# A change to a kernel

A Trainium2 kernel in raw Bass. Each change is traced through the code before it is run; then its result is given, and at the end why.

## The inputs

From the reference program:

~~~python
D_MODEL = 1024
BATCH = 1
SEQ = 256
DEPTH = 1
N_DIFF_HEADS = 8
DIFF_HEAD_DIM = 64
DIFF_V_DIM = 2 * DIFF_HEAD_DIM
DIFF_WIDTH = N_DIFF_HEADS * DIFF_V_DIM
POOL_WINDOWS = (2, 4, 8, 16)
N_POOL_GROUPS = len(POOL_WINDOWS)
POOL_GROUP_DIM = 128
POOL_WIDTH = N_POOL_GROUPS * POOL_GROUP_DIM
N_BRANCHES = 2
IN_COLS = 3 * DIFF_WIDTH + POOL_WIDTH + N_BRANCHES * D_MODEL
ROPE_THETA = 500000.0
ROT_DIM = DIFF_HEAD_DIM // 4
Q_BLOCK = 128
N_EXPERTS = 32
TOP_K = 4
D_FF_EXPERT = D_MODEL
SWIGLU_ALPHA = 1.702
SWIGLU_LIMIT = 7.0
NORM_EPS = 1e-6
SUBLN_EPS = 1e-5
N_MOD = 6
NEG_BIG = -1e30
kernel_name = "hybrid_diffattn_pool_moe_block"
_drawn_inputs = setup_inputs
def setup_inputs(seed: int = 0) -> dict:
    key = jax.random.key(seed)
    ks = jax.random.split(key, 26)
    L, D, E, F = DEPTH, D_MODEL, N_EXPERTS, D_FF_EXPERT
    def nrm(k, shape, s):
        return jax.random.normal(k, shape, jnp.float32) * s
    x = nrm(ks[0], (BATCH, SEQ, D), 1.0)
    c = nrm(ks[1], (BATCH, D), 1.0)
    positions = (jax.random.randint(ks[2], (BATCH, 1), 0, 1024) + jnp.arange(SEQ)[None, :]).astype(jnp.int32)
    return {
        "x": x,
        "c": c,
        "positions": positions,
        "w_ada": nrm(ks[3], (L, D, N_MOD * D), D ** -0.5),
        "b_ada": nrm(ks[4], (L, N_MOD * D), 0.01),
        "g_pre_mix": 1.0 + nrm(ks[5], (L, D), 0.05),
        "w_in": nrm(ks[6], (L, D, IN_COLS), D ** -0.5),
        "lambda_q1": nrm(ks[7], (L, DIFF_HEAD_DIM), 0.1),
        "lambda_k1": nrm(ks[8], (L, DIFF_HEAD_DIM), 0.1),
        "lambda_q2": nrm(ks[9], (L, DIFF_HEAD_DIM), 0.1),
        "lambda_k2": nrm(ks[10], (L, DIFF_HEAD_DIM), 0.1),
        "g_subln": 1.0 + nrm(ks[11], (L, DIFF_V_DIM), 0.05),
        "w_pool": nrm(ks[12], (L, N_POOL_GROUPS, POOL_GROUP_DIM, POOL_GROUP_DIM), POOL_GROUP_DIM ** -0.5),
        "pool_scale": 1.0 + nrm(ks[13], (L, POOL_WIDTH), 0.1),
        "w_proj_a": nrm(ks[14], (L, DIFF_WIDTH, D), DIFF_WIDTH ** -0.5),
        "w_proj_b": nrm(ks[15], (L, POOL_WIDTH, D), POOL_WIDTH ** -0.5),
        "w_out": nrm(ks[16], (L, D, D), D ** -0.5),
        "g_post_mix": 1.0 + nrm(ks[17], (L, D), 0.05),
        "g_pre_ffn": 1.0 + nrm(ks[18], (L, D), 0.05),
        "w_router": nrm(ks[19], (L, D, E), D ** -0.5),
        "b_router": nrm(ks[20], (L, E), 0.01),
        "w_exp1": nrm(ks[21], (L, E, D, 2 * F), D ** -0.5),
        "b_exp1": nrm(ks[22], (L, E, 2 * F), 0.01),
        "w_exp2": nrm(ks[23], (L, E, F, D), F ** -0.5),
        "b_exp2": nrm(ks[24], (L, E, D), 0.01),
        "g_post_ffn": 1.0 + nrm(ks[25], (L, D), 0.05),
    }
def setup_inputs(seed=0):
    import zlib
    import numpy as np
    out = dict(_drawn_inputs(seed))
    spreads = {}
    factors = {'lambda_k1': 64.832,
     'lambda_q2': 3.535,
     'lambda_k2': 12.501,
     'b_router': 3.191,
     'b_exp1': 8.0,
     'b_exp2': 8.0,
     'lambda_q1': 18.384}
    for name, (base, spread) in spreads.items():
        noise = np.random.default_rng([zlib.crc32(name.encode()), seed]).standard_normal(out[name].shape)
        drawn = base * np.exp(spread * noise) if base else spread * noise
        out[name] = __import__('jax').numpy.asarray(drawn.astype(out[name].dtype))
    for name, factor in factors.items():
        out[name] = (out[name] * factor).astype(out[name].dtype)
    return out
~~~

## The kernel

This version passes the check below. Parts that the changes do not touch are left out, as marked.

~~~python
from contextlib import ExitStack
import numpy as np
import concourse.bass as bass
from concourse import mybir
F32 = mybir.dt.float32
I32 = mybir.dt.int32
F32R = mybir.dt.float32r
BF16 = mybir.dt.bfloat16
ALU = mybir.AluOpType
ACT = mybir.ActivationFunctionType
AX = mybir.AxisListType
P = 128
D = 1024
T = 256
NT = T // P
KD = D // P
H = 8
DH = 64
DV = 2 * DH
NG = 4
POOL_W = NG * P
WINDOWS = (2, 4, 8, 16)
ROT = DH // 4
HALF = ROT // 2
THETA = 500000.0
E = 32
TOPK = 4
FF = 1024
FB = FF // P
ALPHA = 1.702
LIMIT = 7.0
EPS = 1e-6
SUB_EPS = 1e-5
LAM_INIT = 0.2
SCALE = DH ** -0.5
BIG = 1e30
IN_COLS = 3 * D + POOL_W + 2 * D
PI = float(np.float32(np.pi))
SLOTS = 128
MAX_ROUNDS = T // SLOTS
assert MAX_ROUNDS == 2
ITEMS = E + TOPK * T // SLOTS + 1
COLS = 512
NSLOT = 4
RAW_SLOTS = 3
SLOT = KD * COLS
C_IDENT = 0
C_MASK = C_IDENT + P
C_TRI = C_MASK + 2 * P
C_IOTA = C_TRI + P
C_FREQ = C_IOTA + P
C_COLS = C_FREQ + HALF
def shape_constants():
    t = np.arange(P)
    c = np.zeros((P, C_COLS), np.float32)
    c[:, C_IDENT:C_IDENT + P] = np.eye(P)
    c[:, C_MASK + P:C_MASK + 2 * P] = np.where(t[None, :] <= t[:, None], 0.0, -BIG)
    c[:, C_TRI:C_TRI + P] = t[:, None] < t[None, :]
    c[:, C_IOTA:C_IOTA + P] = t[None, :]
    c[:, C_FREQ:C_FREQ + HALF] = np.float32(THETA) ** (-np.arange(HALF, dtype=np.float32) * np.float32(2.0 / ROT))
    return c
def pool_bands():
    s, q = np.arange(T)[:, None], np.arange(T)[None, :]
    bands = np.zeros((P, NT, NG, T), np.float32)
    for g, w in enumerate(WINDOWS):
        band = ((s <= q) & (s > q - w)) / np.minimum(q + 1, w) - (s == q)
        for tt in range(NT):
            bands[:, tt, g] = band[tt * P:(tt + 1) * P]
    return bands
ADA_COLS = [0, 1, 2, 3]
# ... lines 71 to 73 left out
N_IN = IN_COLS // COLS
CHUNKS = ([("ada", b) for b in ADA_COLS] + [("in", b) for b in range(N_IN)]
          + [("ada", b) for b in ADA_GATE1 + ADA_COLS2 + ADA_GATE2]
          + [("pa", 0), ("pa", 1), ("pb", 0), ("out", 0), ("out", 1)])
NPRE = len(CHUNKS)
W1_CHUNKS = 4
W2_CHUNKS = 2
CH = W1_CHUNKS + W2_CHUNKS
KH = KD // 2
HALF_CHUNK = KH * COLS
HI_RING, LO_RING = 4, 3
HALVES = 2 * CH
PARTS = 3
Z_EARLY = 7
FILLS = ([(("in", b), tt) for b in range(Z_EARLY, N_IN) for tt in range(NT)]
         + [(("ada", b), None) for b in ADA_GATE1 + ADA_COLS2 + ADA_GATE2])
FILL_CHUNKS = {c for c, _ in FILLS}
FILL_LAST = {c: f for f, (c, _) in enumerate(FILLS)}
FILL_ACT = NT * (N_IN - Z_EARLY)
UNITS = H * NT
assert len(FILLS) == UNITS
R_BADA, R_C = 0, 48
R_GPM, R_GPF = R_C + KD, R_C + 2 * KD
R_PS = R_C + 3 * KD
R_GSUB = R_PS + NG
R_ALL = R_GSUB + 1
SENTINEL = -3.0e38
TAKEN = -3.3e38
def turn_parts():
    rest, parts = 2 * np.pi, []
    for bits in (10, 10, 24):
        scale = 2.0 ** (bits - 1 - np.floor(np.log2(rest)))
        parts.append(float(np.float32(np.floor(rest * scale) / scale)))
        rest -= parts[-1]
    return parts
TURN_PARTS = turn_parts()
def block_kernel(nc, A, out):
    w_ada, w_in = A["w_ada"][0], A["w_in"][0]
    w1, w2 = A["w_exp1"][0], A["w_exp2"][0]
    with ExitStack() as ctx:
        def sb(name, shape, dt=F32):
            return ctx.enter_context(nc.sbuf_tensor(name, shape, dt))
        def sem(name):
            return ctx.enter_context(nc.semaphore(name))
# ... lines 118 to 120 left out
        gt = sb("gt", [P, 2, D])
        ones = sb("ones", [P, P])
        st = sb("st", [P, 16])
        root = sb("root", [P, 3, NT * H])
# ... lines 125 to 145 left out
        def pre(name, shape, dt=F32):
            return before.enter_context(nc.sbuf_tensor(name, shape, dt))
# ... lines 148 to 168 left out
            lams = pre("lams", [P, 4, DH])
            lam = pre("lam", [P, 4])
            sm = pre("sm", [P, 2, 2, T])
            out_ss = pre("out_ss", [P, 2 * NT])
            nbias = pre("nbias", [P, 2, 2])
            rsum = pre("rsum", [P, 2, 2])
            rinv = pre("rinv", [P, 2, 2])
            attT = pre("attT", [P, 2, NT, P])
            ss_h = pre("ss_h", [P, NT, H])
            wr = pre("wr", [P, KD, E])
            br = pre("br", [P, E])
            top8 = pre("top8", [P, NT, 8])
            repl = pre("repl", [P, NT, E + 8])
            negtop = pre("negtop", [P, NT])
            wsum = pre("wsum", [P, NT])
        w_hi = sb("w_hi", [P, HI_RING, HALF_CHUNK], F32R)
        w_lo = sb("w_lo", [P, LO_RING, HALF_CHUNK], F32R)
        xe_hi = sb("xe_hi", [P, KD, SLOTS], F32R)
        xe_lo = sb("xe_lo", [P, KD, SLOTS], F32R)
        act_t = sb("act_t", [P, FF])
        aT_hi = sb("aT_hi", [P, FB, SLOTS], F32R)
        aT_lo = sb("aT_lo", [P, FB, SLOTS], F32R)
        zg = sb("zg", [P, COLS // 2])
        zu = sb("zu", [P, COLS // 2])
        sg = sb("sg", [P, COLS // 2])
        ye_hi = sb("ye_hi", [P, D], F32R)
        ye_lo = sb("ye_lo", [P, D], F32R)
        selT = sb("selT", [P, T], F32R)
        wslot = sb("wslot", [P, 1])
        ps = [ctx.enter_context(nc.psum_tensor(f"ps{b}", [P, COLS], F32)) for b in range(4)]
        ps_s = [ctx.enter_context(nc.psum_tensor(f"pss{b}", [P, 2, COLS], F32)) for b in range(2)]
        def bank(b):
            return ps[b - 4][:, :] if b >= 4 else ps_s[b // 2][:, b % 2, :]
        qk_flat = qk[:, :, :].rearrange("p a b -> p (a b)")
        xn = qk_flat[:, 0:NT * D].rearrange("p (a b) -> p a b", a=NT)
        o = xn
        mixed = xn
        mg = qk_flat[:, NT * D:2 * NT * D].rearrange("p (a b) -> p a b", a=NT)
        h2 = mg
        gpost = mg
        qkT_flat = qkT[:, :, :].rearrange("p a b -> p (a b)")
        squares = qkT_flat[:, 0:2 * NT * COLS].rearrange("p (a b) -> p a b", a=2 * NT)
        oT = qkT[:, 0:KD, :]
        g_flat = gates[:, :, :].rearrange("p a b -> p (a b)")
        dT = g_flat[:, 0:NG * T].rearrange("p (g t) -> p g t", g=NG)
        b1raw = v[:, :, :].rearrange("p a b -> p (a b)")[0:PARTS * E, :]
        wpool = g_flat[:, 1536:2048].rearrange("p (g d) -> p g d", g=NG)
        bands = g_flat[:, 2048:4096].rearrange("p (a g t) -> p a g t", a=NT, g=NG)
        yT = u[:, :, :].rearrange("p a b -> p (a b)").rearrange("p (g t) -> p g t", g=NG)
        b2 = g_flat[0:E, 3072:4096]
        y_sb = ring[:, 0, 0:NT * D].rearrange("p (a b) -> p a b", a=NT)
        y_junk = ring[:, 1, 0:D]
        ident = consts[:, C_IDENT:C_IDENT + P]
        def raw_chunk(j):
            return ring[:, j % RAW_SLOTS, :]
        chunk_loaded = [sem(f"chunk{j}_loaded") for j in range(CH)]
        slot_loaded = [sem(f"slot{s}_loaded") for s in range(NSLOT)]
        rows_loaded = sem("rows_loaded")
# ... lines 227 to 284 left out
        ex_ready = sem("ex_ready")
        comb_ready = sem("comb_ready")
        comb_turned = sem("comb_turned")
        combT_ready = sem("combT_ready")
        places_done = sem("places_done")
        items_ready = sem("items_ready")
        rounds_ready = sem("rounds_ready")
        rounds_summed = sem("rounds_summed")
        before_ready = sem("before_ready")
        before_done = sem("before_done")
        tables_ready = sem("tables_ready")
        pool_step = sem("pool_step")
        half_done = sem("half_done")
        hi_ready = sem("hi_ready")
        lo_ready = sem("lo_ready")
        l1_used = sem("l1_used")
        gate_ready = sem("gate_ready")
        sig_ready = sem("sig_ready")
        a_ready = sem("a_ready")
        a_turned = sem("a_turned")
        aT_hi_ready = sem("aT_hi_ready")
        aT_lo_ready = sem("aT_lo_ready")
        gathered = sem("gathered")
        xe_hi_ready = sem("xe_hi_ready")
        xe_lo_ready = sem("xe_lo_ready")
        onehot_ready = sem("onehot_ready")
        sel_turned = sem("sel_turned")
        sel_ready = sem("sel_ready")
        ye_hi_ready = sem("ye_hi_ready")
        ye_lo_ready = sem("ye_lo_ready")
        y_done = sem("y_done")
        y_squared = sem("y_squared")
        dve_step = sem("dve_step")
        prel_ready = sem("prel_ready")
        y_ready = sem("y_ready")
        g_act_ready = sem("g_act_ready")
        b1_ready = sem("b1_ready")
        stored = sem("stored")
        block = ctx.enter_context(nc.Block())
        @block.sync
        def _(sp):
            def source(kind, b):
                if kind == "ada":
                    return w_ada[:, b * COLS:(b + 1) * COLS].rearrange("(k p) n -> p k n", p=P)
                if kind == "in":
                    return w_in[:, b * COLS:(b + 1) * COLS].rearrange("(k p) n -> p k n", p=P)
                if kind == "pa":
                    return A["w_proj_a"][0][:, b * COLS:(b + 1) * COLS].rearrange("(k p) n -> p k n", p=P)
                if kind == "pb":
                    return A["w_proj_b"][0].rearrange("(k p) n -> p k n", p=P)
                return A["w_out"][0][:, b * COLS:(b + 1) * COLS].rearrange("(k p) n -> p k n", p=P)
            def wait_used(n):
                kind, b = CHUNKS[n]
                if kind == "ada" and b in ADA_COLS:
                    sp.wait_ge(mod_done, b + 1)
                elif kind == "in" and b < Z_EARLY:
                    sp.wait_ge(z_done, NT * (b + 1))
                elif (kind, b) in FILL_CHUNKS:
                    sp.wait_ge(fill_done, FILL_LAST[(kind, b)] + 1)
# ... lines 344 to 349 left out
            def load_expert(e, j):
                if j < W1_CHUNKS:
                    src = w1[bass.ds(e, 1), :, j * COLS:(j + 1) * COLS]
                else:
                    src = w2[bass.ds(e, 1), :, (j - W1_CHUNKS) * COLS:(j - W1_CHUNKS + 1) * COLS]
                sp.dma_start(raw_chunk(j).rearrange("p (k n) -> p k n", n=COLS), src.rearrange("a (k p) n -> p (a k) n", p=P)).then_inc(chunk_loaded[j], 16)
            for dst, src in (
# ... lines 357 to 365 left out
            def load(n):
                kind, b = CHUNKS[n]
                if n >= NSLOT:
                    wait_used(n - NSLOT)
                shape = KD if kind != "pb" else NG
                dst = ring[:, n % NSLOT, :].rearrange("p (k n) -> p k n", k=shape)
                sp.dma_start(dst, source(kind, b)).then_inc(slot_loaded[n % NSLOT], 16)
# ... lines 373 to 405 left out
            sp.wait_ge(items_ready, 1)
            last_item = sp.value_load(last_i[0:1, 0:1], min_val=E - 1, max_val=ITEMS - 2)
            with sp.Fori(0, last_item) as n:
                e = sp.value_load(item_e_i[0:1, bass.ds(n + 1, 1)], min_val=0, max_val=E - 1)
                for j in range(CH):
# ... lines 411 to 417 left out
        def _(pe):
            def chunk(n, k=KD):
                return ring[:, n % NSLOT, :].rearrange("p (k n) -> p k n", k=k)
            def wait_chunk(n):
                pe.wait_ge(slot_loaded[n % NSLOT], 16 * (n // NSLOT + 1))
            def turn(src, done, group, b):
                for kk in range(2):
                    for tt in range(NT):
                        at = kk * T + tt * P
                        last = nc.tensor.transpose(bank(b)[:, at:at + P],
                                                   src[:, tt, (2 * group + kk) * P:(2 * group + kk + 1) * P], ident)
                last.then_inc(done, 1)
            def product(dst, lhs, rhs, k_tiles):
                for k in range(k_tiles):
                    last = nc.tensor.matmul(dst, lhs(k), rhs(k), start=(k == 0), stop=(k == k_tiles - 1))
                return last
            def modulation(n, dst):
                return product(dst, lambda k: silu_rep[:, k, :], lambda k: chunk(n)[:, k, :], KD)
# ... lines 436 to 472 left out
            def scores(i):
                h, tt = i // NT, i % NT
                n = (tt + 1) * P
                if i >= 2:
                    pe.wait_ge(scores_copied, i - 1)
                for c in range(2):
                    last = nc.tensor.matmul(ps_s[i % 2][:, c, 0:n], qkT[c * DH:(c + 1) * DH, h, tt * P:(tt + 1) * P],
                                            qkT[c * DH:(c + 1) * DH, H + h, 0:n], start=True, stop=True)
                last.then_inc(scores_done, 1)
# ... lines 482 to 494 left out
            def turn_probs(i):
                pe.wait_ge(att_ready, i + 1)
                if i >= 1:
                    pe.wait_ge(attT_ready, i)
                for kb in range(i % NT + 1):
                    last = nc.tensor.transpose(bank(4)[:, kb * P:(kb + 1) * P], sm[:, i % 2, 0, kb * P:(kb + 1) * P],
                                               ident)
                last.then_inc(att_turned, 1)
            def values(i):
                h, tt = i // NT, i % NT
                pe.wait_ge(attT_ready, i + 1)
                if i >= 1:
                    pe.wait_ge(o_copied, i)
                product(bank(5)[:, 0:DV], lambda kb: attT[:, i % 2, kb, :], lambda kb: v[:, kb, h * DV:(h + 1) * DV],
                        tt + 1).then_inc(pv_done, 1)
# ... lines 510 to 566 left out
            product(bank(5)[:, 0:E], lambda s: tri, lambda s: mask[:, 0, :], 1)
            product(bank(5)[:, E:2 * E], lambda s: (ones[:, :], tri)[s], lambda s: mask[:, s, :], 2)
            product(bank(5)[0:E, 2 * E:2 * E + 1], lambda s: mask[:, s, :], lambda s: ones[:, 0:1], NT
                    ).then_inc(places_done, 1)
            pe.wait_ge(rounds_ready, 1)
            nc.tensor.matmul(bank(4)[0:E, 4 * E:4 * E + 1], tri[0:E, 0:E], rounds[:, :], start=True, stop=True
                             ).then_inc(rounds_summed, 1)
            pe.wait_ge(before_ready, 1)
            nc.tensor.matmul(bank(5)[:, 4 * E:4 * E + 2 * ITEMS + 1], ones[0:E, :], before_n[:, :], start=True, stop=True
                             ).then_inc(before_done, 1)
            def gather(count, half):
                pe.wait_ge(onehot_ready, count)
                for kk in range(KH):
                    k = half * KH + kk
                    for part in range(PARTS):
                        for tt in range(NT):
                            last = nc.tensor.matmul(bank(6 + half)[:, kk * SLOTS:(kk + 1) * SLOTS],
                                                    hp[:, part, tt, k * P:(k + 1) * P], onehot[:, tt, :],
                                                    start=(part == 0 and tt == 0), stop=(part == PARTS - 1 and tt == NT - 1))
                last.then_inc(gathered, 1)
            def chunk_product(j, n, hi, lo, e):
                dst = bank(4 + j % 2)[:, :]
                if j < W1_CHUNKS:
                    nc.tensor.matmul(dst, pick[:, bass.ds(e, 1), :].rearrange("p a t -> p (a t)"),
                                     b1p[:, j * COLS:(j + 1) * COLS], start=True, stop=False)
                for half in range(2):
                    unit = 2 * j + half
                    pe.wait_ge(lo_ready, n * HALVES + (unit + 1))
                    if half and j == W1_CHUNKS:
                        pe.wait_ge(aT_hi_ready, n * 2 + 2)
                        pe.wait_ge(aT_lo_ready, n * 2 + 2)
                    for kk in range(KH):
                        k = half * KH + kk
                        w_h = w_hi[:, unit % HI_RING, kk * COLS:(kk + 1) * COLS]
                        w_l = w_lo[:, unit % LO_RING, kk * COLS:(kk + 1) * COLS]
                        nc.tensor.matmul(dst, hi[:, k, :], w_h, start=(k == 0 and j >= W1_CHUNKS), stop=False)
                        nc.tensor.matmul(dst, hi[:, k, :], w_l, start=False, stop=False)
                        last = nc.tensor.matmul(dst, lo[:, k, :], w_h, start=False, stop=(k == KD - 1))
                    last.then_inc(half_done, 1)
            def turn_activations(j, n):
                pe.wait_ge(a_ready, n * W1_CHUNKS + (j + 1))
                for f in range(2 * j, 2 * j + 2):
                    last = nc.tensor.transpose(bank(6 + j // 2)[:, (f % 4) * SLOTS:(f % 4 + 1) * SLOTS],
                                               act_t[:, f * P:(f + 1) * P], ident)
                if j % 2:
                    last.then_inc(a_turned, 1)
            def scatter(last_one):
                for i in range(2 * NT):
                    tt, half = i // 2, i % 2
                    for part in (ye_hi, ye_lo):
                        last = nc.tensor.matmul(bank(i)[:, :], selT[:, tt * P:(tt + 1) * P],
                                                part[:, half * COLS:(half + 1) * COLS], start=False,
                                                stop=last_one and part is ye_lo, skip_group_check=True)
                if last_one:
                    last.then_inc(y_done, 1)
            pe.wait_ge(comb_ready, 1)
            for tt in range(NT):
                last = nc.tensor.transpose(bank(4)[0:E, tt * P:(tt + 1) * P], comb[:, tt, :], ident)
            last.then_inc(comb_turned, 1)
            for half in range(2):
                gather(1, half)
            pe.wait_ge(combT_ready, 1)
            pe.wait_ge(b2_loaded, 16)
            pe.wait_ge(h2_ready, 4)
            for i in range(2 * NT):
                tt, half = i // 2, i % 2
                nc.tensor.matmul(bank(i)[:, :], combT[:, tt * P:(tt + 1) * P],
                                 b2[:, half * COLS:(half + 1) * COLS], start=True, stop=False, skip_group_check=True)
            pe.wait_ge(items_ready, 1)
            pe.wait_ge(tables_ready, 1)
            last_item = pe.value_load(last_i[0:1, 0:1], min_val=E - 1, max_val=ITEMS - 2)
            def item(n, ahead):
                e = pe.value_load(item_e_i[0:1, bass.ds(n, 1)], min_val=0, max_val=E - 1)
                pe.wait_ge(xe_hi_ready, n * 2 + 2)
                pe.wait_ge(xe_lo_ready, n * 2 + 2)
                for j in range(W1_CHUNKS):
                    if j < 2:
                        pe.wait_ge(ye_lo_ready, n * 2 + (j + 1))
                    else:
                        pe.wait_ge(l1_used, n * W1_CHUNKS + (j - 1))
                    chunk_product(j, n, xe_hi, xe_lo, e)
                    if j == 1:
                        pe.wait_ge(sel_ready, n + 1)
                        scatter(False)
                        for tt in range(NT):
                            nc.tensor.matmul(bank(7)[:, tt * P:(tt + 1) * P], onehot[:, tt, :], ident_b[:, :],
                                             start=True, stop=True)
                        for part in range(PARTS):
                            for tt in range(NT):
                                last = nc.tensor.matmul(bank(7)[:, T:T + 1], onehot[:, tt, :], cp[:, tt, part, bass.ds(e, 1)],
                                                        start=(part == 0 and tt == 0),
                                                        stop=(part == PARTS - 1 and tt == NT - 1))
                        last.then_inc(sel_turned, 1)
                    if j >= 1:
                        if j == 3:
                            pe.wait_ge(sel_ready, n + 2)
                        turn_activations(j - 1, n)
                if ahead:
                    pe.wait_ge(aT_hi_ready, n * 2 + 1)
                    pe.wait_ge(aT_lo_ready, n * 2 + 1)
                    gather(n + 2, 0)
                turn_activations(3, n)
                for j in range(W1_CHUNKS, CH):
                    pe.wait_ge(l1_used, n * W1_CHUNKS + (j - 1))
                    if j == W1_CHUNKS:
                        pe.wait_ge(aT_hi_ready, n * 2 + 1)
                        pe.wait_ge(aT_lo_ready, n * 2 + 1)
                    chunk_product(j, n, aT_hi, aT_lo, e)
                    if ahead and j == W1_CHUNKS:
                        gather(n + 2, 1)
            with pe.Fori(0, last_item) as n:
                item(n, True)
            item(last_item, False)
            pe.wait_ge(ye_lo_ready, last_item * 2 + 4)
            pe.wait_ge(sel_ready, last_item + 2)
            scatter(True)
        @block.scalar
        def _(act):
            def copy(dst, src):
                return nc.scalar.activation(dst, src, ACT.Copy)
            act.wait_ge(cols_ready, 1)
            nc.scalar.activation(sig_c[:, :], colsT[:, R_C:R_C + KD], ACT.Sigmoid).then_inc(csig_ready, 1)
            act.wait_ge(ang_ready, 1)
            nc.scalar.activation(cs[:, :, :, :], ang[:, 0:2, :, :], ACT.Sin).then_inc(trig_ready, 1)
            for i in range(Z_EARLY * NT):
                b, tt = i // NT, i % NT
                act.wait_ge(z_done, i + 1)
                if i == 4 * NT:
                    act.wait_ge(b1_ready, 1)
                if i == 0:
                    act.wait_ge(x_turned, 4)
                dst = (qk[:, tt, b * COLS:(b + 1) * COLS] if b < 4 else
                       v[:, tt, (b - 4) * COLS:(b - 3) * COLS] if b < 6 else u[:, tt, :])
                copy(dst, bank(i % 4)[:, :]).then_inc(z_copied, 1)
            for j in range(8):
                act.wait_ge(qk_turned, j + 1)
                copy(qkT[:, 2 * j:2 * j + 2, :], bank(4 + j % 4)[:, :]).then_inc(qkT_ready, 1)
            for r, gain in enumerate(("g_post_mix", "g_post_ffn")):
                act.dma_start(gpost[:, r, :], A[gain].broadcast_to((P, D))).then_inc(gpost_loaded, 16)
            for j in range(2):
                act.wait_ge(pool_done, j + 1)
                copy(dT[:, 2 * j:2 * j + 2, :], bank(j)[:, :]).then_inc(pool_copied, 1)
            act.wait_ge(lam_sums, 1)
            nc.scalar.activation(lam[:, 2:4], lam[:, 0:2], ACT.Exp).then_inc(lam_exp, 1)
            def exponents(i):
                n = (i % NT + 1) * P
                act.wait_ge(bias_ready, i + 1)
                for c in range(2):
                    last = nc.scalar.activation(sm[:, i % 2, c, 0:n], sm[:, i % 2, c, 0:n], ACT.Exp,
                                                bias=nbias[:, i % 2, c:c + 1], scale=SCALE,
                                                accum_out=rsum[:, i % 2, c:c + 1])
                    last.then_inc(exp_ready, 1)
            for i in range(UNITS + 2):
                if i < UNITS:
                    exponents(i)
                if i < FILL_ACT:
                    b, tt = FILLS[i][0][1] - Z_EARLY, FILLS[i][1]
                    act.wait_ge(fill_done, i + 1)
                    copy(gates[:, tt, b * COLS:(b + 1) * COLS], bank(6 + i % 2)[:, :]).then_inc(fill_act, 1)
                if 1 <= i <= UNITS:
                    j = i - 1
                    n = j % NT + 1
                    act.wait_ge(att_turned, j + 1)
                    if j >= 2:
                        act.wait_ge(pv_done, j - 1)
                    copy(attT[:, j % 2, 0:n, :], bank(4)[:, 0:n * P]).then_inc(attT_ready, 1)
                if i >= 2:
                    j = i - 2
                    h, tt = j // NT, j % NT
                    act.wait_ge(pv_done, j + 1)
                    nc.scalar.activation(o_sq[:, j % 2, :], bank(5)[:, 0:DV], ACT.Square,
                                         accum_out=ss_h[:, tt, h:h + 1])
                    copy(o[:, tt, h * DV:(h + 1) * DV], bank(5)[:, 0:DV]).then_inc(o_copied, 1)
            for tt in range(NT):
                nc.scalar.activation(gates[:, tt, :], gates[:, tt, :], ACT.Sigmoid).then_inc(gates_ready, 1)
            for j in range(4):
                act.wait_ge(o_turned, j + 1)
                nc.scalar.activation(oT[:, 2 * j:2 * j + 2, :], bank(4 + j)[:, :], ACT.Copy,
                                     scale=gsub[:, 0:1]).then_inc(oT_ready, 1)
            for j in range(4):
                act.wait_ge(m_turned, j + 1)
                copy(hT[:, 2 * j:2 * j + 2, :], bank(4 + j)[:, :]).then_inc(mT_ready, 1)
            for i in range(2 * NT):
                act.wait_ge(out_done, i + 1)
                nc.scalar.activation(squares[:, i, :], bank(i)[:, :], ACT.Square,
                                     accum_out=out_ss[:, i:i + 1]).then_inc(out_squared, 1)
            for j in range(4):
                act.wait_ge(h2_back, j + 1)
                copy(hp[:, 0, :, 2 * j * P:(2 * j + 2) * P], bank(j)[:, :].rearrange("p (t c) -> p t c", t=NT)
                     ).then_inc(h2_part1, 1)
            act.wait_ge(mg_ready, 2 * NT)
# ... lines 758 to 762 left out
            act.wait_ge(comb_turned, 1)
            copy(combT[:, :], bank(4)[0:E, 0:T]).then_inc(combT_ready, 1)
            def rounded_weights(unit, n):
                j, half = unit // 2, unit % 2
                if half == 0:
                    if j < CH:
                        act.wait_ge(chunk_loaded[j], n * 16 + 16)
                    else:
                        act.wait_ge(chunk_loaded[j - CH], n * 16 + 32)
                if unit >= HI_RING:
                    act.wait_ge(half_done, n * HALVES + (unit - HI_RING + 1))
                nc.scalar.activation(w_hi[:, unit % HI_RING, :],
                                     raw_chunk(j)[:, half * HALF_CHUNK:(half + 1) * HALF_CHUNK],
                                     ACT.Copy).then_inc(hi_ready, 1)
            def rounded_tokens(count, half):
                act.wait_ge(gathered, count)
                copy(xe_hi[:, half * KH:(half + 1) * KH, :], bank(6 + half)[:, :]).then_inc(xe_hi_ready, 1)
            for unit in range(3):
                rounded_weights(unit, 0)
            for half in range(2):
                rounded_tokens(half + 1, half)
            for unit in range(3, 5):
                rounded_weights(unit, 0)
            act.wait_ge(items_ready, 1)
            last_item = act.value_load(last_i[0:1, 0:1], min_val=E - 1, max_val=ITEMS - 2)
            def item(n, ahead):
                def sigmoid(j):
                    act.wait_ge(gate_ready, n * W1_CHUNKS + (j + 1))
                    nc.scalar.activation(sg[:, :], zg[:, :], ACT.Sigmoid, scale=ALPHA).then_inc(sig_ready, 1)
                def weights(unit):
                    if ahead or unit < HALVES:
                        rounded_weights(unit, n)
                for j in range(CH):
                    if j == 3:
                        sigmoid(j)
                    weights(2 * j + 5)
                    if j < 3:
                        sigmoid(j)
                    if j == 1:
                        act.wait_ge(sel_turned, n + 1)
                        copy(wslot[:, :], bank(7)[:, T:T + 1])
                        copy(selT[:, :], bank(7)[:, 0:T]).then_inc(sel_ready, 1)
                        act.wait_ge(sel_ready, n + 2)
                    if j == 2:
                        act.wait_ge(a_turned, n * 2 + 1)
                        copy(aT_hi[:, 0:FB // 2, :], bank(6)[:, :]).then_inc(aT_hi_ready, 1)
                    if j == 3:
                        if ahead:
                            rounded_tokens(n * 2 + 3, 0)
                        act.wait_ge(a_turned, n * 2 + 2)
                        copy(aT_hi[:, FB // 2:FB, :], bank(7)[:, :]).then_inc(aT_hi_ready, 1)
                    if j >= W1_CHUNKS:
                        half = j - W1_CHUNKS
                        act.wait_ge(half_done, n * HALVES + (2 * j + 2))
                        nc.scalar.activation(ye_hi[:, half * COLS:(half + 1) * COLS], bank(4 + half)[:, :], ACT.Copy,
                                             scale=wslot[:, 0:1]).then_inc(ye_hi_ready, 1)
                    if ahead and j == W1_CHUNKS:
                        rounded_tokens(n * 2 + 4, 1)
                    weights(2 * j + 6)
            with act.Fori(0, last_item) as n:
                item(n, True)
            item(last_item, False)
            act.wait_ge(y_done, 1)
            for tt in range(NT):
                nc.scalar.activation(y_junk, ps_s[tt][:, :, :].rearrange("p a b -> p (a b)"), ACT.Square,
                                     accum_out=st[:, 6 + tt:7 + tt]).then_inc(y_squared, 1)
                act.wait_ge(y_squared, tt + 1)
        @block.vector
        def _(dve):
            steps = [0]
            def step(ins):
                steps[0] += 1
                ins.then_inc(dve_step, 1)
                dve.wait_ge(dve_step, steps[0])
            def inverse_rms(ss, width, eps):
                n = int(np.prod(ss.shape[1:]))
                v_, r_, t_ = (root[:, k, 0:n] for k in range(3))
                step(nc.vector.tensor_scalar(v_, ss, 1.0 / width, eps, ALU.mult, ALU.add))
                step(nc.vector.tensor_scalar(t_.bitcast(I32), v_.bitcast(I32), 1, None, ALU.logical_shift_right))
                step(nc.vector.tensor_scalar(r_.bitcast(I32), t_.bitcast(I32), -1.0, float(0x5F3759DF),
                                             ALU.mult, ALU.add))
                step(nc.vector.tensor_scalar(v_, v_, -0.5, None, ALU.mult))
                for dst in (r_, r_, ss):
                    step(nc.vector.tensor_tensor(t_, r_, r_, ALU.mult))
                    step(nc.vector.tensor_tensor(t_, t_, v_, ALU.mult))
                    step(nc.vector.scalar_tensor_tensor(dst, t_, 1.5, r_, ALU.add, ALU.mult))
            def rms(src, at):
                for tt in range(NT):
                    step(nc.vector.tensor_tensor_reduce(junk[:, :], src[:, tt, :], src[:, tt, :], 1.0, 0.0,
                                                        ALU.mult, ALU.add, st[:, at + tt:at + tt + 1]))
                inverse_rms(st[:, at:at + NT], D, EPS)
# ... lines 854 to 871 left out
            ROUND = 1.5 * 2.0 ** 23
# ... lines 873 to 882 left out
            def modulation(at, cols, bias, gain):
                step(nc.vector.tensor_tensor(mod[:, at:at + 2, :], cols, colsT[:, bias:bias + 2 * KD], ALU.add))
                step(nc.vector.scalar_tensor_tensor(mod[:, at + 1, :], mod[:, at + 1, :], 1.0,
                                                    colsT[:, gain:gain + KD], ALU.add, ALU.mult))
            def row_to_columns(row, cols):
                for j in range(COLS // P):
                    last = nc.vector.tensor_tensor_reduce(junk[:, j * P:(j + 1) * P], row[:, j * P:(j + 1) * P], ident,
                                                          1.0, 0.0, ALU.mult, ALU.add, cols[:, j:j + 1])
                return last
            def modulate(turned, at, ready):
                for k in range(KD):
                    dve.wait_ge(turned, k // 2 + 1)
                    nc.vector.tensor_scalar(hT[:, k, :], bank(4 + k // 2)[:, (k % 2) * T:(k % 2 + 1) * T],
                                            mod[:, at + 1, k:k + 1], mod[:, at, k:k + 1], ALU.mult, ALU.add
                                            ).then_inc(ready, 1)
# ... lines 898 to 930 left out
            def mask_scores(i):
                n = (i % NT + 1) * P
                b = i % 2
                dve.wait_ge(scores_done, i + 1)
                if i >= 2:
                    dve.wait_ge(att_turned, i - 1)
                causal = consts[:, C_MASK + 2 * P - n:C_MASK + 2 * P].unsqueeze(1).broadcast_to((P, 2, n))
                nc.vector.tensor_tensor(sm[:, b, :, 0:n], ps_s[b][:, :, 0:n], causal, ALU.add).then_inc(scores_copied, 1)
                dve.wait_ge(scores_copied, i + 1)
                step(nc.vector.tensor_reduce(nbias[:, b, :], sm[:, b, :, 0:n], AX.X, ALU.max))
                nc.vector.tensor_scalar(nbias[:, b, :], nbias[:, b, :], -SCALE, None, ALU.mult).then_inc(bias_ready, 1)
            def combine(i):
                n = (i % NT + 1) * P
                b = i % 2
                dve.wait_ge(exp_ready, 2 * (i + 1))
                step(nc.vector.reciprocal(rinv[:, b, :], rsum[:, b, :]))
                step(nc.vector.tensor_scalar(rinv[:, b, 1:2], rinv[:, b, 1:2], lam[:, 0:1], None, ALU.mult))
                step(nc.vector.tensor_scalar(sm[:, b, 1, 0:n], sm[:, b, 1, 0:n], rinv[:, b, 1:2], None, ALU.mult))
                nc.vector.scalar_tensor_tensor(sm[:, b, 0, 0:n], sm[:, b, 0, 0:n], rinv[:, b, 0:1],
                                               sm[:, b, 1, 0:n], ALU.mult, ALU.add).then_inc(att_ready, 1)
# ... lines 951 to 1010 left out
            step(nc.vector.memset(logit[:, :, E:E + 8], SENTINEL))
            step(nc.vector.memset(ones[:, :], 1.0))
            dve.wait_ge(logits_done, 1)
            step(nc.vector.tensor_tensor(logit[:, :, 0:E], bank(4)[:, 0:NT * E].rearrange("p (t e) -> p t e", t=NT),
# ... lines 1015 to 1046 left out
            def one_hot(e, n, then):
                then(nc.vector.tensor_scalar(prel[:, :], posm[:, :, bass.ds(e, 1)],
                                             item_base[:, bass.ds(n, 1)], None, ALU.subtract))
                for tt in range(NT):
                    last = nc.vector.tensor_scalar(onehot[:, tt, :], consts[:, C_IOTA:C_IOTA + SLOTS],
                                                   prel[:, tt:tt + 1], None, ALU.is_equal)
                last.then_inc(onehot_ready, 1)
            def item_tables():
                dve.wait_ge(before_done, 1)
                table = bank(5)[:, 4 * E:4 * E + 2 * ITEMS + 1]
                step(nc.vector.tensor_scalar(item_e_i[:, :], table[:, 0:ITEMS], float(E - 1), None, ALU.min))
                step(nc.vector.tensor_scalar(last_i[:, :], table[:, 2 * ITEMS:], -1.0, None, ALU.add))
                step(nc.vector.tensor_tensor(item_base[:, :], items, table[:, ITEMS:2 * ITEMS], ALU.subtract))
                nc.vector.tensor_scalar(item_base[:, :], item_base[:, :], float(SLOTS), None, ALU.mult
                                        ).then_inc(items_ready, 1)
                dve.wait_ge(items_ready, 1)
# ... lines 1063 to 1078 left out
            nc.vector.memset(ye_lo[:, :].bitcast(F32), 0.0).then_inc(ye_lo_ready, 2)
            nc.vector.memset(selT[:, :].bitcast(F32), 0.0).then_inc(sel_ready, 1)
            dve.wait_ge(ye_lo_ready, 2)
            dve.wait_ge(sel_ready, 1)
            last_item = dve.value_load(last_i[0:1, 0:1], min_val=E - 1, max_val=ITEMS - 2)
            def rest_weights(unit, n):
                j, half = unit // 2, unit % 2
                if unit >= LO_RING:
                    dve.wait_ge(half_done, n * HALVES + (unit - LO_RING + 1))
                dve.wait_ge(hi_ready, n * HALVES + (unit + 1))
                nc.vector.tensor_tensor(w_lo[:, unit % LO_RING, :],
                                        raw_chunk(j)[:, half * HALF_CHUNK:(half + 1) * HALF_CHUNK],
                                        w_hi[:, unit % HI_RING, :].bitcast(F32), ALU.subtract).then_inc(lo_ready, 1)
            def rest_tokens(count, half):
                dve.wait_ge(xe_hi_ready, count)
                nc.vector.tensor_tensor(xe_lo[:, half * KH:(half + 1) * KH, :], bank(6 + half)[:, :],
                                        xe_hi[:, half * KH:(half + 1) * KH, :].bitcast(F32), ALU.subtract
                                        ).then_inc(xe_lo_ready, 1)
# ... lines 1097 to 1100 left out
            def item(n, ahead):
                def link(ins):
                    ins.then_inc(prel_ready, 1)
                    dve.wait_ge(prel_ready, n + 1)
                def clamp(j):
                    dve.wait_ge(half_done, n * HALVES + (2 * j + 2))
                    if j:
                        dve.wait_ge(a_ready, n * W1_CHUNKS + j)
                    z = bank(4 + j % 2)[:, :]
                    nc.vector.tensor_scalar(zg[:, :], z[:, 0:COLS:2], LIMIT, None, ALU.min).then_inc(gate_ready, 1)
                    nc.vector.tensor_scalar(zu[:, :], z[:, 1:COLS:2], LIMIT, -LIMIT, ALU.min, ALU.max
                                            ).then_inc(l1_used, 1)
                def activate(j):
                    dve.wait_ge(sig_ready, n * W1_CHUNKS + (j + 1))
                    dve.wait_ge(gate_ready, n * W1_CHUNKS + (j + 1))
                    dve.wait_ge(l1_used, n * W1_CHUNKS + (j + 1))
                    nc.vector.tensor_tensor(zg[:, :], zg[:, :], sg[:, :], ALU.mult).then_inc(g_act_ready, 1)
                    dve.wait_ge(g_act_ready, n * W1_CHUNKS + (j + 1))
                    nc.vector.scalar_tensor_tensor(act_t[:, j * 2 * P:(j + 1) * 2 * P], zu[:, :], 1.0, zg[:, :],
                                                   ALU.add, ALU.mult).then_inc(a_ready, 1)
                def rest_activations(half):
                    dve.wait_ge(aT_hi_ready, n * 2 + (half + 1))
                    blocks = slice(half * FB // 2, (half + 1) * FB // 2)
                    nc.vector.tensor_tensor(aT_lo[:, blocks, :], bank(6 + half)[:, :], aT_hi[:, blocks, :].bitcast(F32),
                                            ALU.subtract).then_inc(aT_lo_ready, 1)
                def rest_results(half):
                    dve.wait_ge(ye_hi_ready, n * 2 + (half + 1))
                    own = slice(half * COLS, (half + 1) * COLS)
                    nc.vector.scalar_tensor_tensor(ye_lo[:, own], bank(4 + half)[:, :], wslot[:, 0:1],
                                                   ye_hi[:, own].bitcast(F32), ALU.mult, ALU.subtract
                                                   ).then_inc(ye_lo_ready, 1)
                def weights(unit):
                    if ahead or unit < HALVES:
                        rest_weights(unit, n)
                for j in range(CH):
# ... lines 1136 to 1145 left out
                    elif j == 3:
# ... lines 1147 to 1152 left out
                        weights(2 * j + 5)
                    elif j == W1_CHUNKS:
                        weights(2 * j + 4)
                        if ahead:
                            rest_tokens(n * 2 + 4, 1)
                        weights(2 * j + 5)
                    else:
# ... lines 1160 to 1162 left out
                        weights(2 * j + 5)
            with dve.Fori(0, last_item) as n:
                item(n, True)
            item(last_item, False)
            dve.wait_ge(y_squared, NT)
            inverse_rms(st[:, 6:6 + NT], D, EPS)
# ... lines 1169 to 1176 left out
            def step(ins):
                steps[0] += 1
                ins.then_inc(pool_step, 1)
                pool.wait_ge(pool_step, steps[0])
# ... lines 1181 to 1194 left out
_INS = ["x", "c", "positions", "w_ada", "b_ada", "g_pre_mix", "w_in", "lambda_q1", "lambda_k1", "lambda_q2",
        "lambda_k2", "g_subln", "w_pool", "pool_scale", "w_proj_a", "w_proj_b", "w_out", "g_post_mix", "g_pre_ffn",
        "w_router", "b_router", "w_exp1", "b_exp1", "w_exp2", "b_exp2", "g_post_ffn"]
def kernel(**inputs):
    import concourse.bacc as bacc
    from concourse.bass_utils import run_bass_kernel_spmd
    nc = bacc.Bacc("TRN2", target_bir_lowering=False, num_devices=1)
    arrays, aps = {}, {}
    inputs["shape_constants"] = shape_constants()
    inputs["pool_bands"] = pool_bands()
    for name in _INS + ["shape_constants", "pool_bands"]:
        a = np.ascontiguousarray(inputs[name])
        arrays[f"in_{name}_dram"] = a
        aps[name] = nc.dram_tensor(f"in_{name}_dram", a.shape, mybir.dt.from_np(a.dtype), kind="ExternalInput").ap()
    out = nc.dram_tensor("out_dram", (1, T, D), F32, kind="ExternalOutput").ap()
# ... lines 1210 to 1213 left out
~~~

## The check

Each version is built for the chip and then run in the instruction-level simulator with its race detector on. The run must end, and the outputs must be finite and agree with the reference within bounds. A version can fail by a data race, a semaphore race, a deadlock, NaN or inf, wrong values, a read of memory that it has not written, or a refusal by the build. The simulator fills memory that was never written with NaN and refuses most reads of bytes that still belong to an earlier tile. The race detector takes semaphore waits and drains, with what follows from them, as order. Queue order serves between TensorE's matmuls and transposes, except in the row-tile case below; on another engine it does not order a compute instruction's write after an earlier compute instruction's read, whatever the distance. It also counts as data races, when nothing orders them, two engines on one PSUM bank and 32-partition quadrant, reads included; two matmuls from different row tiles of one tiling mode into one bank and quadrant; and two Pool instructions in which different Q7 cores both read or both write the same 16 partitions, the cores being counted from each operand's start partition. A wait on an engine's compute instruction covers its earlier compute instructions. Most reads of SBUF or PSUM bytes last written under another tensor's name are refused, padding included.

## Change 1, to the kernel above

~~~diff
--- before.py
+++ after.py
@@ -194,6 +194,7 @@
         ye_hi = sb("ye_hi", [P, D], F32R)
         ye_lo = sb("ye_lo", [P, D], F32R)
         selT = sb("selT", [P, T], F32R)
+        sel_next = sb("sel_next", [P, T])
         wslot = sb("wslot", [P, 1])
         ps = [ctx.enter_context(nc.psum_tensor(f"ps{b}", [P, COLS], F32)) for b in range(4)]
         ps_s = [ctx.enter_context(nc.psum_tensor(f"pss{b}", [P, 2, COLS], F32)) for b in range(2)]
@@ -310,9 +311,10 @@
         onehot_ready = sem("onehot_ready")
         sel_turned = sem("sel_turned")
         sel_ready = sem("sel_ready")
+        sel_copied = sem("sel_copied")
         ye_hi_ready = sem("ye_hi_ready")
         ye_lo_ready = sem("ye_lo_ready")
-        y_done = sem("y_done")
+        scattered = sem("scattered")
         y_squared = sem("y_squared")
         dve_step = sem("dve_step")
         prel_ready = sem("prel_ready")
@@ -617,8 +619,7 @@
                         last = nc.tensor.matmul(bank(i)[:, :], selT[:, tt * P:(tt + 1) * P],
                                                 part[:, half * COLS:(half + 1) * COLS], start=False,
                                                 stop=last_one and part is ye_lo, skip_group_check=True)
-                if last_one:
-                    last.then_inc(y_done, 1)
+                last.then_inc(scattered, 1)
             pe.wait_ge(comb_ready, 1)
             for tt in range(NT):
                 last = nc.tensor.transpose(bank(4)[0:E, tt * P:(tt + 1) * P], comb[:, tt, :], ident)
@@ -646,8 +647,6 @@
                         pe.wait_ge(l1_used, n * W1_CHUNKS + (j - 1))
                     chunk_product(j, n, xe_hi, xe_lo, e)
                     if j == 1:
-                        pe.wait_ge(sel_ready, n + 1)
-                        scatter(False)
                         for tt in range(NT):
                             nc.tensor.matmul(bank(7)[:, tt * P:(tt + 1) * P], onehot[:, tt, :], ident_b[:, :],
                                              start=True, stop=True)
@@ -659,12 +658,14 @@
                         last.then_inc(sel_turned, 1)
                     if j >= 1:
                         if j == 3:
-                            pe.wait_ge(sel_ready, n + 2)
+                            pe.wait_ge(sel_copied, n + 1)
                         turn_activations(j - 1, n)
                 if ahead:
                     pe.wait_ge(aT_hi_ready, n * 2 + 1)
                     pe.wait_ge(aT_lo_ready, n * 2 + 1)
                     gather(n + 2, 0)
+                pe.wait_ge(sel_ready, n + 1)
+                scatter(False)
                 turn_activations(3, n)
                 for j in range(W1_CHUNKS, CH):
                     pe.wait_ge(l1_used, n * W1_CHUNKS + (j - 1))
@@ -792,6 +793,7 @@
                 def weights(unit):
                     if ahead or unit < HALVES:
                         rounded_weights(unit, n)
+                nc.scalar.activation(sg[:, 0:1], wslot[:, :], ACT.Sigmoid)
                 for j in range(CH):
                     if j == 3:
                         sigmoid(j)
@@ -801,8 +803,8 @@
                     if j == 1:
                         act.wait_ge(sel_turned, n + 1)
                         copy(wslot[:, :], bank(7)[:, T:T + 1])
-                        copy(selT[:, :], bank(7)[:, 0:T]).then_inc(sel_ready, 1)
-                        act.wait_ge(sel_ready, n + 2)
+                        copy(sel_next[:, :], bank(7)[:, 0:T]).then_inc(sel_copied, 1)
+                        act.wait_ge(sel_copied, n + 1)
                     if j == 2:
                         act.wait_ge(a_turned, n * 2 + 1)
                         copy(aT_hi[:, 0:FB // 2, :], bank(6)[:, :]).then_inc(aT_hi_ready, 1)
@@ -811,6 +813,9 @@
                             rounded_tokens(n * 2 + 3, 0)
                         act.wait_ge(a_turned, n * 2 + 2)
                         copy(aT_hi[:, FB // 2:FB, :], bank(7)[:, :]).then_inc(aT_hi_ready, 1)
+                    if j == W1_CHUNKS:
+                        act.wait_ge(scattered, n + 1)
+                        copy(selT[:, :], sel_next[:, :]).then_inc(sel_ready, 1)
                     if j >= W1_CHUNKS:
                         half = j - W1_CHUNKS
                         act.wait_ge(half_done, n * HALVES + (2 * j + 2))
@@ -822,7 +827,7 @@
             with act.Fori(0, last_item) as n:
                 item(n, True)
             item(last_item, False)
-            act.wait_ge(y_done, 1)
+            act.wait_ge(scattered, last_item + 2)
             for tt in range(NT):
                 nc.scalar.activation(y_junk, ps_s[tt][:, :, :].rearrange("p a b -> p (a b)"), ACT.Square,
                                      accum_out=st[:, 6 + tt:7 + tt]).then_inc(y_squared, 1)
~~~

### Trace

1. Hunks in order.
- `sel_next` added, SBUF [P, 256] F32.
- `sel_copied` added; `y_done` replaced by `scattered`.
- `scatter` now increments `scattered` every time (banks 0-3, `selT`, `ye_hi`, `ye_lo`).
- PE `item`: `sel_ready, n + 1` and `scatter(False)` leave `j == 1`.
- PE `j == 3` now waits on `sel_copied, n + 1` before bank 7 is turned into.
- PE: the wait and scatter reappear after `gather(n + 2, 0)` and before `turn_activations(3, n)`.
- ACT `item`: a Sigmoid is added at the top, writing `sg[:, 0:1]` from `wslot`.
- ACT `j == 1`: bank 7 is copied to `sel_next`, with `sel_copied`.
- ACT `j == W1_CHUNKS`: waits on `scattered, n + 1`, then copies `sel_next` to `selT`, with `sel_ready`.
- ACT tail: waits on `scattered, last_item + 2`.

2. Space: `sel_next` adds 1024 bytes per partition. The total cannot be formed, because allocations are left out.

3. Counts of `sel_ready`. The DVE memset of `selT` gives 1. ACT adds one per item, so after item n the value is n+2. PE in item 0 needs 1, met by the memset; item 5 needs 6, met by item 4's copy. The final wait, `last_item + 2`, equals 1 + (last_item + 1).

4. Counts of `scattered`. Item 0 raises it to 1 and ACT waits for 1. Item last_item raises it to last_item+1, and `scatter(True)` makes last_item+2. The tail wait asks for exactly that, so the squares read banks 0-3 after all scatters.

5. Could ACT and PE wait on each other at `j == 4`? ACT's `weights(13)` precedes `scattered`; when it applies it waits on `half_done` n*12+10, which PE reaches after its scatter. The wait directly before PE's scatter is `sel_ready, n + 1`, met by the previous item's copy or, in item 0, by the memset. `turn_activations(3, n)` and chunk 4 come after it, and need `a_ready` and ACT's j = 3 copies, which stand before the new wait. No cycle appears.

6. Does the later scatter see the right `ye_hi` and `ye_lo`? They are overwritten at j = 4 and 5 only after `half_done` n*12+10 or +12. Those increments come from PE matmuls issued after the scatter, and the Trainium skill says that matmuls complete in program order. The previous item's values are covered by `ye_lo_ready, n * 2 + 2` at j = 1, whose DVE writer waited on `ye_hi_ready`. Item 0 has the `ye_lo` memset; the initial `ye_hi` write is in left-out lines, and the old scatter already read it in item 0.

7. Is `selT` overwritten while read? ACT waits on `scattered, n + 1`, from the scatter's last matmul. The source `sel_next` was written at j = 1 and fenced by `act.wait_ge(sel_copied, n + 1)`, so the read is ordered.

8. Is `sel_next` rewritten in item n+1 before the copy to `selT` has read it? After that copy, ACT issues the `ye_hi` writes. DVE waits on `ye_hi_ready`, raises `ye_lo_ready`, and PE needs both counts before item n+1's `sel_turned`, on which ACT waits. That chain covers the read.

9. Bank 7: PE writes the selection, ACT reads it into `wslot` and `sel_next`, and PE overwrites it in `turn_activations(2, n)` at j = 3. The `sel_copied, n + 1` wait covers both ACT reads. The scatter's banks 0-3 are disjoint from the item's working banks 4-7.

10. The added instruction is
`nc.scalar.activation(sg[:, 0:1], wslot[:, :], ACT.Sigmoid)`.
Who writes `wslot` before it? The printed writer is `copy(wslot[:, :], bank(7)[:, T:T + 1])` at `j == 1`. For item n ≥ 1, that is the previous item's copy, fenced by `sel_copied`. For item 0, the new line runs before the `j` loop, and so before the first copy. Before that item ACT runs `rounded_weights` for units 0-4, `rounded_tokens` and `value_load`; none writes `wslot`.

11. Could another engine have initialised it? The printed DVE memsets are for `ye_lo` and `selT`, and the diff adds none. DVE lines just before them are left out. The printed old readers of `wslot` are the `ye_hi` activation and `rest_results`, both at the item's end and after the copy, so they needed no initial value. Nor does ACT wait before the new read on anything tied to such a write: its last waits are `chunk_loaded`, `half_done`, `gathered` and `items_ready`. The bytes in item 0 are therefore never written, or last written under a `pre` tensor's name if the address is reused. Either is a bad read.

12. Does the result matter? `sg[:, 0:1]` is overwritten by `sigmoid(0)` before DVE uses it, so outputs would not carry the value. The read itself is still of an unwritten operand, and `Fori(0, last_item)` with last_item ≥ 31 always runs item 0.

13. Remaining neighbours. Does the new read of `wslot` race with the write at j = 1? `sigmoid(1)` waits on `gate_ready` n*4+2; `clamp(1)` waited on `a_ready` n*4+1, whose producer waited on `sig_ready` n*4+1, from `sigmoid(0)`, issued after the new line. The read is covered.

14. Does the new write of `sg` hit DVE's read of the previous item's `sg`? ACT's `a_turned` wait at j = 3 rests on `a_ready` for j = 3, which follows `g_act_ready`. That closes it. Against `sigmoid(0)`, the overlapping write has only ACT's queue between; ScalarE is strict FIFO by the Trainium skill, which leaves a lesser doubt about the detector.

15. Weighing: the handshake for the moved scatter holds in counts and order. The certain fault is the first item's read of `wslot`, before any visible write, on every schedule. It is met before any possible complaint over the two `sg` writes. A NaN report would be a second face of the same read. The forecast is a refused read of unwritten or foreign bytes.

Verdict before the run: it reads memory that it has not written, or goes out of bounds (chance of passing: 6 in 100).

### Result

The version read memory that it had not written, or went out of bounds.

~~~text
RuntimeError: Attempt to read data for sbuf tensor wslot (id: 83) accessed memory that's uninitialized
~~~

## Trying a fix

Steps 10 and 11 found it: the uninitialized `wslot` in the message is the operand of the added Sigmoid in item 0. The repair supplies initialised input: `ones`, set before `items_ready`. A separate output, `warm`, also removes step 14's doubt about two unfenced `sg` writes.

~~~diff
--- before.py
+++ after.py
@@ -197,4 +197,5 @@
         sel_next = sb("sel_next", [P, T])
         wslot = sb("wslot", [P, 1])
+        warm = sb("warm", [P, 1])
         ps = [ctx.enter_context(nc.psum_tensor(f"ps{b}", [P, COLS], F32)) for b in range(4)]
         ps_s = [ctx.enter_context(nc.psum_tensor(f"pss{b}", [P, 2, COLS], F32)) for b in range(2)]
@@ -794,5 +795,5 @@
                     if ahead or unit < HALVES:
                         rounded_weights(unit, n)
-                nc.scalar.activation(sg[:, 0:1], wslot[:, :], ACT.Sigmoid)
+                nc.scalar.activation(warm[:, :], ones[:, 0:1], ACT.Sigmoid)
                 for j in range(CH):
                     if j == 3:
~~~

ACT waits on `items_ready` before item 0, and DVE's fenced memset of `ones` precedes it, so the read is written and ordered. The next item's `warm` write is covered through `sig_ready`, `a_ready` and `a_turned`. `warm` adds four bytes of data per partition before padding. The main risk is that left-out DVE lines at j = 1 to 3 rely on the old time of `sel_ready`, which the first fault would have hidden. A pass is likely. Chance of passing: 84 in 100.

The patched version passed the check.

The run confirms that the early Sigmoid on written input and the moved scatter pass together; it was not run on a chip. The patch removes the read of unwritten memory, whose value reached no output, adds no wait and keeps both the early Sigmoid and the moved scatter. The risk that the forecast placed in left-out DVE lines did not show. The switch from `sg` to `warm` was not tested alone, so the run does not show that it was needed.

## Why change 1 failed

The deciding rule is the stated check: most reads of memory that was never written are refused, an ordinary Sigmoid's input such as this one among them, even where the result is discarded. Before the change, the printed readers of `wslot` came only at `j >= W1_CHUNKS`, after the copy at `j == 1`.

On a chip the stray value would go only to `sg[:, 0:1]`, which `sigmoid(0)` rewrites before DVE's `activate(0)` reads it. By the code and the strict FIFO that the Trainium skill gives ScalarE, no output would change; this was not run on a chip.

The trace in hindsight. Step 10 decided it, and step 12 rightly showed that item 0 always runs and that the value is dead. Step 11 has a false sentence: "The printed DVE memsets are for `ye_lo` and `selT`". The printed DVE code also has memsets of `logit[:, :, E:E + 8]` and `ones[:, :]`; none of the four touches `wslot`, so the finding stands. Its claim that ACT waits on nothing tied to such a write is also too strong: DVE raises `items_ready`, so that wait would have covered any DVE write issued before it. Step 11 also rested on left-out DVE lines, and the message settles that they had not written `wslot` before the read. It says uninitialized and names no `pre` tensor, which points to the first of the step's two alternatives. Step 14's doubt over two ACT writes to `sg` stays open: the patched version writes `warm` instead, so it lacks that pair. The moved scatter of steps 3 to 9 stays in the patched version, which passed.

To carry over. When an added instruction reads an existing buffer at the top of a loop body, check the first trip: find a write that is ordered before it, even if the result is discarded.
